# A change to a kernel

A Trainium2 kernel in Tile for eight cores. Each change is traced through the code before it is run; then its result is given, and at the end why.

## The inputs

From the reference program:

~~~python
D_MODEL = 2048
BATCH = 1
SEQ = 256
DEPTH = 1
MEM_LEN = 256
HEAD_DIM = 128
CONV_WIDTH = D_MODEL // 2
ATTN_WIDTH = D_MODEL - CONV_WIDTH
N_ATTN_HEADS = ATTN_WIDTH // HEAD_DIM
CONV_KERNEL = 31
MOBA_BLOCK = 256
MOBA_TOPK = 3
MOBA_Q_CHUNK = 16
N_XATTN_HEADS = 4
XATTN_HEAD_DIM = 128
XATTN_WIDTH = N_XATTN_HEADS * XATTN_HEAD_DIM
D_FF = 5632
ROPE_THETA = 10000.0
RMS_EPS = 1e-6
LN_EPS = 1e-5
FFN_RES_SCALE = 0.5
IN_PROJ_WIDTH = 2 * CONV_WIDTH + 3 * ATTN_WIDTH
NEG_INF = -1e30
kernel_name = 'hybrid_conformer_moba_macaron_layer'
_drawn_inputs = setup_float32
def setup_float32(seed: int = 0) -> dict:
    key = jax.random.key(0)
    ks = jax.random.split(key, 26)
    L = DEPTH
    def w(k, shape, fan_in):
        return jax.random.normal(k, shape, jnp.float32) * (fan_in ** -0.5)
    def gain(k, n):
        return 1.0 + 0.05 * jax.random.normal(k, (L, n), jnp.float32)
    def small(k, shape):
        return 0.02 * jax.random.normal(k, shape, jnp.float32)
    return {
        'x': jax.random.normal(ks[0], (BATCH, SEQ, D_MODEL), jnp.float32),
        'mem': jax.random.normal(ks[1], (BATCH, MEM_LEN, D_MODEL), jnp.float32),
        'ffn1_pre_g': gain(ks[2], D_MODEL),
        'ffn1_w_gu': w(ks[3], (L, D_MODEL, 2 * D_FF), D_MODEL),
        'ffn1_w_down': w(ks[4], (L, D_FF, D_MODEL), D_FF),
        'ffn1_post_g': gain(ks[5], D_MODEL),
        'mix_pre_g': gain(ks[6], D_MODEL),
        'w_in': w(ks[7], (L, D_MODEL, IN_PROJ_WIDTH), D_MODEL),
        'conv_w_dw': w(ks[8], (L, CONV_KERNEL, CONV_WIDTH), CONV_KERNEL),
        'conv_b_dw': small(ks[9], (L, CONV_WIDTH)),
        'conv_ln_g': gain(ks[10], CONV_WIDTH),
        'conv_ln_b': small(ks[11], (L, CONV_WIDTH)),
        'w_out': w(ks[12], (L, CONV_WIDTH + ATTN_WIDTH, D_MODEL), CONV_WIDTH + ATTN_WIDTH),
        'mix_post_g': gain(ks[13], D_MODEL),
        'xattn_pre_g': gain(ks[14], D_MODEL),
        'mem_g': gain(ks[15], D_MODEL),
        'xattn_w_q': w(ks[16], (L, D_MODEL, XATTN_WIDTH), D_MODEL),
        'xattn_w_kv': w(ks[17], (L, D_MODEL, 2 * XATTN_WIDTH), D_MODEL),
        'xattn_w_o': w(ks[18], (L, XATTN_WIDTH, D_MODEL), XATTN_WIDTH),
        'xattn_post_g': gain(ks[19], D_MODEL),
        'ffn2_pre_g': gain(ks[20], D_MODEL),
        'ffn2_w_gu': w(ks[21], (L, D_MODEL, 2 * D_FF), D_MODEL),
        'ffn2_w_down': w(ks[22], (L, D_FF, D_MODEL), D_FF),
        'ffn2_post_g': gain(ks[23], D_MODEL),
    }
def setup_float32(seed=0):
    import zlib
    import numpy as np
    out = dict(_drawn_inputs(seed))
    spreads = {}
    factors = {'conv_ln_b': 4.165, 'ffn2_pre_g': 2.994, 'ffn2_post_g': 4.301}
    for name, (base, spread) in spreads.items():
        noise = np.random.default_rng([zlib.crc32(name.encode()), seed]).standard_normal(out[name].shape)
        drawn = base * np.exp(spread * noise) if base else spread * noise
        out[name] = __import__('jax').numpy.asarray(drawn.astype(out[name].dtype))
    for name, factor in factors.items():
        out[name] = (out[name] * factor).astype(out[name].dtype)
    return out
def setup_inputs():
    return {k: jnp.asarray(v).astype(jnp.bfloat16) for k, v in setup_float32(0).items()}
~~~

## The kernel

This version passes the check below. Parts that the changes do not touch are left out, as marked.

~~~python
import numpy as np
import concourse.bass as bass
from concourse import mybir
from concourse.masks import make_identity
ALL = ("core_a", "core_b", "hbm")
P = 128
NCH = 16
FF = 704
BF = mybir.dt.bfloat16
F32 = mybir.dt.float32
AF = mybir.ActivationFunctionType
OP = mybir.AluOpType
AX = mybir.AxisListType
GROUPS = [list(range(8))]
WINDOW = 3
def input_shard_spec():
    return {
        "ffn1_w_down": (None, ALL, None),
        "ffn2_w_down": (None, ALL, None),
        "conv_w_dw": (None, None, ALL),
        "conv_b_dw": (None, ALL),
        "conv_ln_g": (None, ALL),
        "conv_ln_b": (None, ALL),
        "xattn_w_kv": (None, None, ALL),
    }
def _rope_tables():
    inv = 1.0 / (10000.0 ** (np.arange(0, 128, 2, dtype=np.float32) / np.float32(128)))
    ang = np.arange(256, dtype=np.float32)[:, None] * inv[None, :].astype(np.float32)
    c, s = np.cos(ang).T.astype(np.float32), np.sin(ang).T.astype(np.float32)
    t = np.zeros((128, 2, 256), np.float32)
    t[:64, 0], t[64:, 0] = c, c
    t[:64, 1], t[64:, 1] = s, -s
    return t
def kernel(tc, ins, outs):
    nc = tc.nc
    out = outs[0]
    PE, ACT, DVE, POOL, SP = nc.tensor, nc.scalar, nc.vector, nc.gpsimd, nc.sync
    pid = SP.partition_id()
    rope_dram = nc.inline_tensor(_rope_tables(), "rope_tables")
    SYNC = mybir.DependencyInfo(mybir.DependencyClass.Sync, mybir.DependencyReason.DATA)
    import contextlib
    with contextlib.ExitStack() as es:
        pool = es.enter_context(tc.sbuf_pool(name="per", bufs=1))
        tmp = es.enter_context(tc.sbuf_pool(name="tmp", bufs=1))
        pp = es.enter_context(tc.psum_pool(name="pp", bufs=1))
        def T(shape, dt, name, **k):
            return pool.tile(shape, dt, name=name, **k)
        def PS(shape, dt=F32, tag="big"):
            return pp.tile(shape, dt, name="ps_" + tag, tag=tag, bufs={"big": 6, "sm": 2}[tag])
# ... lines 50 to 52 left out
        def S(t, fn):
            plan.append((t, len(plan), fn))
        def run_plan():
            for _, _, fn in sorted(plan, key=lambda e: e[:2]):
                fn()
            plan.clear()
        def L(dst, src, window=WINDOW):
            d = SP.dma_start(out=dst, in_=src)
            if hold:
                tc.add_manual_dep(d.ins, hold.pop().ins.name, SYNC, reason="pace")
            if len(loads) >= window:
                tc.add_manual_dep(d.ins, loads[-window].ins.name, SYNC, reason="pace")
            loads.append(d)
        g1a = T([16, P], BF, "g1a")
        ACT.dma_start(out=g1a[:], in_=ins["ffn1_pre_g"][0].rearrange("(c p) -> c p", p=P))
        xT = T([P, NCH, 256], BF, "xT", tag="xT")
# ... lines 69 to 74 left out
        def gu_tiles(n):
            w = ins[f"ffn{n}_w_gu"][0].rearrange("k (two n) -> k two n", two=2)
            ts = []
            for c in range(NCH):
                t = T([P, 2, FF], BF, f"wgu_{n}_{c}", tag=f"wgu{c}")
                L(t[:], w[c * P:(c + 1) * P, :, bass.ds(pid * FF, FF)], WINDOW)
                ts.append(t)
            return ts
# ... lines 83 to 96 left out
        hT = T([P, 6, 256], BF, "hT")
# ... lines 98 to 108 left out
        wina = [T([P, 4, 3, P], BF, f"win{g}", tag=f"win{g}") for g in range(4)]
        def Lwin(ts, s0, s1):
            for g in range(4):
                for s in range(s0, s1):
                    L(ts[g][:, :, s - s0, :], win_d[g * 512:(g + 1) * 512, s, bass.ds(pid * P, P)].rearrange("(c p) n -> p c n", p=P), 4)
# ... lines 114 to 131 left out
        def Lxo(q):
            for s in range(2):
                L(wxo[q][:, s * 1024:(s + 1) * 1024], wxo_d[:, q, s * 1024:(s + 1) * 1024], 4)
# ... lines 135 to 141 left out
        ident = T([P, P], BF, "ident")
# ... lines 143 to 169 left out
        def bc_tok(g, n=16):
            return g.unsqueeze(2).broadcast_to([P, NCH, n])
        def bc_chunk(r):
            return r.unsqueeze(1).broadcast_to([P, NCH, 16])
        def rows_T(rows, g, dst, q, tag="sm"):
            pt = PS([P, 4, 256], BF, tag)
            for j in range(4):
                c = q * 4 + j
                for h in range(2):
                    PE.transpose(pt[:, j, h * P:(h + 1) * P], rows[h][:, c * P:(c + 1) * P], ident[:])
            for j in range(4):
                c = q * 4 + j
                if j % 2:
                    ACT.activation(dst[:, c, :], pt[:, j, :], AF.Copy, scale=g[:, c:c + 1])
                else:
                    DVE.tensor_scalar(dst[:, c, :], pt[:, j, :], g[:, c:c + 1], None, op0=OP.mult)
        def rows_rms(rows, rB, h, t):
            def squares():
                ss = tmp.tile([P, 2], F32, name="ss", bufs=2)
                for q in range(2):
                    s = slice(q * 1024, (q + 1) * 1024)
                    junk = tmp.tile([P, 1024], BF, name="junk", tag="gl_s", bufs=2)
# ... lines 192 to 195 left out
                st = tmp.tile([P, 1], F32, name="sst", bufs=2)
                DVE.tensor_tensor(st[:], ss[:, 0:1], ss[:, 1:2], op=OP.add)
                rs = tmp.tile([P, 1], F32, name="rs1", bufs=2)
                ACT.activation(rs[:], st[:], AF.Ln, bias=eps_r[:], scale=1.0 / 2048)
                ACT.activation(rs[:], rs[:], AF.Exp, scale=-0.5)
                dg = tmp.tile([P, P], F32, name="dgr", bufs=2)
                DVE.tensor_scalar(dg[:], ident[:], rs[:], None, op0=OP.mult)
                S_[h] = dg
            def spread():
                pr = PS([P, P], F32, "sm")
                PE.matmul(pr[:], lhsT=ones_f[:], rhs=S_[h][:], start=True, stop=True)
                DVE.tensor_copy(rB[:, h * P:(h + 1) * P], pr[:])
            S_ = [None, None]
            S(t, squares)
            S(t + 6, spread)
        def sigmoid(e, g):
            ACT.activation(e, g, AF.Exp, scale=-1.0)
            ACT.activation(e, e, AF.Ln, bias=1.0)
            ACT.activation(e, e, AF.Exp, scale=-1.0)
        class GateUp:
            def __init__(self, w, rhs, rB, h):
                self.w, self.rhs, self.rB, self.h = w, rhs, rB, h
                self.banks = [PS([P, 2, 2, P]) for _ in range(3)]
                self.started = set()
            def mm(self, j, c):
                r = self.banks[j // 2][:, j % 2]
                w = self.w
                if j < 5:
                    for u in range(2):
                        st = j // 2 not in self.started
                        self.started.add(j // 2)
                        PE.matmul(r[:, u, :], lhsT=w[c][:, u, j * P:(j + 1) * P], rhs=self.rhs(c), start=st, stop=(c == NCH - 1), skip_group_check=True)
                else:
                    assert 2 in self.started
                    for u in range(2):
                        PE.matmul(r[u * 64:(u + 1) * 64, 0, :], lhsT=w[c][:, u, 640:704], rhs=self.rhs(c), start=False, stop=(c == NCH - 1), skip_group_check=True, tile_position=(0, u * 64))
            def k_major(self, c):
                for j in (4, 0, 1, 2, 3):
                    self.mm(j, c)
            def m_major(self, c0, ts):
                for t, b in zip(ts, (2, 0, 1)):
                    def step(b=b):
                        for j in (2 * b, 2 * b + 1):
                            for c in range(0 if j == 5 else c0, NCH):
                                self.mm(j, c)
                        self.evac(b)
                    S(t, step)
            def evac(self, b):
                r = self.banks[b]
                gs = tmp.tile([P, 2, 2, P], F32, name="gl_s", tag="gl_s", bufs=2)
                gc = tmp.tile([P, 2, P], F32, name="gl_g", bufs=2)
                e = tmp.tile([P, 2, P], F32, name="gl_e", bufs=2)
                cols = slice(self.h * P, (self.h + 1) * P)
                hTb = hT[:, 2 * b:2 * b + 2, cols]
                rB = self.rB
                if b < 2:
                    DVE.tensor_tensor(gs[:].rearrange("p a b t -> p (a b) t"), r[:].rearrange("p a b t -> p (a b) t"), rB.unsqueeze(1).broadcast_to([P, 4, P]), op=OP.mult)
                    DVE.tensor_scalar(gc[:], gs[:, :, 0, :], -40.0, None, op0=OP.max)
                    sigmoid(e[:], gc[:])
                    flush()
                    DVE.tensor_tensor(gs[:, :, 1, :], gc[:], gs[:, :, 1, :], op=OP.mult)
                    fins.append(lambda: DVE.tensor_tensor(hTb, gs[:, :, 1, :], e[:], op=OP.mult))
                else:
                    DVE.tensor_tensor(gs[:, 0], r[:, 0], rB.unsqueeze(1).broadcast_to([P, 2, P]), op=OP.mult)
                    DVE.tensor_tensor(gs[:, 1, 0, :], r[:, 1, 0, :], rB, op=OP.mult)
                    DVE.tensor_scalar(gc[:, 0, :], gs[:, 0, 0, :], -40.0, None, op0=OP.max)
                    DVE.tensor_scalar(gc[64:128, 1, :], gs[0:64, 1, 0, :], -40.0, None, op0=OP.max)
                    sigmoid(e[:, 0, :], gc[:, 0, :])
                    sigmoid(e[64:128, 1, :], gc[64:128, 1, :])
                    flush()
                    DVE.tensor_tensor(gs[:, 0, 1, :], gc[:, 0, :], gs[:, 0, 1, :], op=OP.mult)
                    DVE.tensor_tensor(gs[64:128, 1, 1, :], gc[64:128, 1, :], gs[64:128, 1, 0, :], op=OP.mult)
                    def fin():
                        DVE.tensor_tensor(hTb[:, 0, :], gs[:, 0, 1, :], e[:, 0, :], op=OP.mult)
                        DVE.tensor_tensor(hTb[64:128, 1, :], gs[64:128, 1, 1, :], e[64:128, 1, :], op=OP.mult)
                    fins.append(fin)
        fins = []
        def flush():
            while fins:
                fins.pop(0)()
        Y = [None, None]
        def new_Y(h, nm):
            Y[h] = T([P, 8, NCH, 16], BF, f"Y{h}_{nm}", tag=f"Y{h}")
            return Y[h]
        evac_flip = [0]
        def evac_Y(y, m0, ps, on=None):
            o = y[:, :, m0:m0 + 4, :].rearrange("p s m t -> p m s t")
            i = ps[:].rearrange("p (m s t) -> p m s t", m=4, s=8)
            evac_flip[0] ^= 1
            if on == "dve" or on is None and evac_flip[0]:
                DVE.tensor_copy(o, i)
            else:
                ACT.copy(o, i)
        def down(w, hT, h, y, t, tag="big", on=None, t_last=None, order=(4, 5, 0, 1, 2, 3)):
            def group(q, ks):
                for j in range(4):
                    m = q * 4 + j
                    for k in ks:
                        PE.matmul(pd[q][:, j * P:(j + 1) * P], lhsT=w[k][:, m * P:(m + 1) * P], rhs=hT[:, k, h * P:(h + 1) * P],
                                  start=(j == 0 and k == order[0]), stop=(k == order[-1]), skip_group_check=True)
            pd = [None] * 4
            def early(q):
                pd[q] = PS([P, 512], F32, tag)
                group(q, order[:4])
            def late(q):
                group(q, order[4:])
                evac_Y(y(), q * 4, pd[q], on)
            def whole(q):
                pd[q] = PS([P, 512], F32, tag)
                group(q, order)
                evac_Y(y(), q * 4, pd[q], "dve" if t_last and q == 3 else on)
            S(t, lambda: early(0))
            S(t + 1.0, lambda: early(1))
            S(t + 2.1, lambda: late(0))
            S(t + 2.6, lambda: late(1))
            S(t + 3.2, lambda: whole(2))
            S(t_last or t + 4.8, lambda: whole(3))
        def reduce_scatter(h, y, nm):
            R = T([P, NCH, 16], BF, f"R{h}_{nm}", tag=f"R{h}")
            with tc.collective(replica_groups=GROUPS, shared_outs=[R[:].rearrange("p c t -> p (c t)")], shared_ins=[y[:].rearrange("p s c t -> p s (c t)")], sems=1, stream=f"s{h}") as cc:
                src, dst = y[:].rearrange("p s c t -> p s (c t)"), R[:].rearrange("p c t -> p (c t)")
                inc = cc.remote_dma_broadcast_einops(dst, src, remote_sem=cc.sems[0], reduce="R p S n -> S p n", op=OP.add)
                cc.wait_inc(cc.sems[0], inc, acquire=[dst], acquire_for_writing=[src])
            return R
        def all_gather(h, u, nm, rv=None):
            U = T([P, 8, NCH, 16], BF, f"U{h}_{nm}", tag=f"U{h}")
            dst, src = U[:].rearrange("p r c t -> p r (c t)"), u[:].rearrange("p c t -> p (c t)")
            if rv is None:
                with tc.collective(replica_groups=GROUPS, shared_outs=[dst], sems=1, stream=f"s{h}") as cc:
                    inc = cc.remote_dma_broadcast_einops(dst, src, remote_sem=cc.sems[0], repeat="R p n -> S p R n")
# ... lines 326 to 334 left out
        class Stats:
            def __init__(self, h):
                self.h = h
            def squares(self, v):
                self.sq = tmp.tile([P, NCH, 16], BF, name=f"st_sq{self.h}")
                sq_ins.append(ACT.activation(self.sq[:], v, AF.Square))
            def sums(self):
                self.ps = PS([P, 16], F32, "sm")
                for c in range(NCH):
                    PE.matmul(self.ps[:], lhsT=ones_d[:], rhs=self.sq[:, c, :], start=(c == 0), stop=(c == NCH - 1))
            def rsqrt(self):
                self.sums()
                r = tmp.tile([P, 16], F32, name=f"st_r{self.h}", bufs=2)
                ACT.activation(r[:], self.ps[:], AF.Ln, bias=eps_r[:])
                ACT.activation(r[:], r[:], AF.Exp, scale=-0.5)
                self.r = r
        def post_norm(y, gname, hprev, nm, h, t, done, pre=None):
            st = Stats(h)
            def first():
                st.squares(y())
                st.t1 = tmp.tile([P, NCH, 16], F32, name=f"pn_t1{h}", tag=f"wa{h}")
                DVE.tensor_tensor(st.t1[:], y(), bc_tok(GV[gname]), op=OP.mult)
            def last():
                hn = T([P, NCH, 16], F32, f"hres{h}_{nm}", tag=f"hres{h}_{'ab'[ord(nm) % 2]}")
                t2 = tmp.tile([P, NCH, 16], F32, name=f"pn_t2{h}", tag=f"wb{h}")
                DVE.tensor_tensor(t2[:], st.t1[:], bc_chunk(st.r[:]), op=OP.mult)
                DVE.tensor_tensor(hn[:], t2[:], hprev(), op=OP.add)
                u = None
                if pre is not None:
                    u = tmp.tile([P, NCH, 16], BF, name=f"pr_u{h}")
                    DVE.tensor_tensor(u[:], hn[:], bc_tok(GV[pre]), op=OP.mult)
                done(hn, u)
# ... lines 367 to 369 left out
        def pre_scale(v, h, t, done):
            st = Stats(h)
            S(t, lambda: st.squares(v()))
            S(t + 0.5, st.rsqrt)
            S(t + 0.9, lambda: done(st.r))
# ... lines 375 to 379 left out
        gA = GateUp(wgu1, lambda c: xT[:, c, 0:P], rBx[:, 0:P], 0)
        gB = GateUp(wgu1, lambda c: xT[:, c, P:256], rBx[:, P:256], 1)
        tk = 7.3
        def K(g, c):
            nonlocal tk
            S(tk, lambda: g.k_major(c))
            tk += 0.66
        nb = 0
        for c in range(12):
            K(gA, c)
            if c % 3 != 2:
                K(gB, nb)
                nb += 1
        for c in range(nb, 11):
            K(gB, c)
        gA.m_major(12, (23.6, 25.5, 26.6))
        gB.m_major(11, (27.7, 29.7, 37.5))
        S(30.5, flush)
        S(38.3, flush)
        gT = T([P, 8, NCH], F32, "gT")
        g2T = T([P, 64], F32, "g2T")
        GV = {v: gT[:, i, :] for i, v in enumerate(vecs)}
# ... lines 402 to 404 left out
        def gains():
            pst = PS([P, P], BF, "sm")
            PE.transpose(pst[:], g1[:], ident[:])
            DVE.tensor_copy(gT[:].rearrange("p a b -> p (a b)"), pst[:])
            for i in (1, 7):
                DVE.tensor_scalar(gT[:, i, :], gT[:, i, :], 0.5, None, op0=OP.mult)
            pst = PS([P, 64], BF, "sm")
            PE.transpose(pst[:], g2[:], ident[0:64, 0:64])
            DVE.tensor_copy(g2T[:], pst[:])
        S(17, gains)
        def diags():
            for k in range(31):
                DVE.tensor_scalar(diag[:, k, :], ident[:], g2T[:, 16 + k:17 + k], None, op0=OP.mult)
        S(18.5, diags)
        h0 = [T([P, NCH, 16], F32, f"h0_{h}", tag=f"hres{h}_a") for h in range(2)]
        def own_rows():
            pt = PS([P, NCH, 32], BF, "sm")
            for c in range(NCH):
                PE.transpose(pt[:, c, :], xo[:, c * P:(c + 1) * P], ident[0:32, 0:32])
            for h in range(2):
                DVE.tensor_copy(h0[h][:], pt[:, :, h * 16:(h + 1) * 16])
        S(38.7, own_rows)
        h1, h2, h3 = [None, None], [None, None], [None, None]
        U1, U2 = [None, None], [None, None]
        Rs = [None, None]
        uu, rr_ = [None, None], [None, None]
        def ffn_down(w, hT, h, t, tag, nm, t_last=None):
            S(t - 0.01, lambda: new_Y(h, nm))
            down(w, hT, h, lambda: Y[h], t, tag, "act" if tag == "sm" else None, t_last)
            def rs():
                Rs[h] = reduce_scatter(h, Y[h], nm)
            S(t_last + 0.5 if t_last else t + 6.6, rs)
        def into_mixer(h, t):
            def done(hn, u):
                h1[h], uu[h] = hn, u
            post_norm(lambda: Rs[h][:], "ffn1_post_g", lambda: h0[h][:], "1", h, t, done, "mix_pre_g")
            def ag(r):
                U1[h] = all_gather(h, uu[h], "m", r)
            pre_scale(lambda: h1[h][:], h, t + 2.0, ag)
        ffn_down(wd1, hT, 0, 31.0, "sm", "f1")
        ffn_down(wd1, hT, 1, 38.8, "big", "f1", 46.5)
        S(47.0, lambda: L(wd5[64:128, :], ins["ffn2_w_down"][0, 640:704, :]))
        into_mixer(0, 45.0)
        into_mixer(1, 59.4)
        ybuf = T([P, 30 + 256], BF, "ybuf")
# ... lines 450 to 455 left out
        MIX = ("wc0", "wc8", "glu", "wq0", "cv0", "cv1", "wq8", "co", "cs", "sh", "wq12", "rope", "sc", "sm", "n1", "sm2", "pT", "n2", "val", "wo1", "n3", "wo2", "rs")
        def mixer(h, t):
# ... lines 458 to 460 left out
            def ht(shape, dt, name, tag=None):
                c_[name] = tmp.tile(shape, dt, name=f"{name}{h}", tag=f"{tag or name}{h}")
                return c_[name]
            def win_conv(c0):
                if c0 == 0:
                    c_["psG"] = PS([P, 2, P])
                for c in range(c0, c0 + 8):
                    for s in (1, 0):
                        PE.matmul(c_["psG"][:, s, :], lhsT=winc[c // 4][:, c % 4, s, :], rhs=U1[h][0][:, :, c, :], start=(c == 0 and s == 1), stop=(c == NCH - 1), skip_group_check=True)
            def win_qkv(c0, n=8):
                if c0 == 0:
                    c_["psA"] = PS([P, 3, P])
                for c in range(c0, c0 + n):
                    for s in (0, 1, 2):
                        PE.matmul(c_["psA"][:, s, :], lhsT=wina[c // 4][:, c % 4, s, :], rhs=U1[h][0][:, :, c, :], start=(c == 0 and s == 0), stop=(c == NCH - 1), skip_group_check=True)
            def conv_glu():
                rB = U1[h][1]
                gs = ht([P, 2, P], F32, "cv_s", "wa")
                DVE.tensor_tensor(gs[:], c_["psG"][:], rB.unsqueeze(1).broadcast_to([P, 2, P]), op=OP.mult)
                gc = ht([P, P], F32, "cv_g")
                DVE.tensor_scalar(gc[:], gs[:, 1, :], -40.0, None, op0=OP.max)
                sigmoid(gc[:], gc[:])
                rr = ht([P, 2, P], F32, "rr", "wb")
                DVE.tensor_tensor(rr[:], rope[:, :, t0:t0 + P], rB.unsqueeze(1).broadcast_to([P, 2, P]), op=OP.mult)
                DVE.tensor_tensor(ybuf[:, 30 + t0:30 + t0 + P], gc[:], gs[:, 0, :], op=OP.mult)
            def conv(k0, k1):
                if k0 == 0:
                    c_["pc"] = PS([P, P])
                for k in range(k0, k1):
                    PE.matmul(c_["pc"][:], lhsT=diag[:, k, :], rhs=ybuf[:, t0 + k:t0 + k + P], start=(k == 0), stop=(k == 30))
            def roping():
                psA, rr = c_["psA"], c_["rr"]
                m1 = ht([P, 2, P], F32, "rp1", "wc")
                DVE.tensor_tensor(m1[:], psA[:, 0:2, :], rr[:, 0:1, :].broadcast_to([P, 2, P]), op=OP.mult)
                m2 = ht([P, 2, P], F32, "rp2")
                for a, b in ((0, 64), (64, 0)):
                    DVE.tensor_tensor(m2[a:a + 64], psA[b:b + 64, 0:2, :], rr[b:b + 64, 1:2, :].broadcast_to([64, 2, P]), op=OP.mult)
                DVE.tensor_tensor(qT[:, t0:t0 + P], m1[:, 0, :], m2[:, 0, :], op=OP.add)
                DVE.tensor_tensor(kT[:, t0:t0 + P], m1[:, 1, :], m2[:, 1, :], op=OP.add)
                DVE.tensor_tensor(ht([P, P], BF, "vT")[:], psA[:, 2, :], U1[h][1], op=OP.mult)
            def conv_out():
                yc = ht([P, 2, P], F32, "yc")
                ACT.activation(yc[:, 1, :], c_["pc"][:], AF.Square, bias=conv_b)
                ACT.activation(yc[:, 0, :], c_["pc"][:], AF.Identity, bias=conv_b)
            nk = (h + 1) * P
            def scores():
                c_["pS"] = PS([P, nk])
                PE.matmul(c_["pS"][:], lhsT=qT[:, t0:t0 + P], rhs=kT[:, 0:nk], start=True, stop=False, skip_group_check=True)
                PE.matmul(c_["pS"][:, t0:t0 + P], lhsT=ident[:], rhs=mask[:], start=False, stop=True, skip_group_check=True)
                c_["pv"] = PS([P, P], BF, "sm")
                PE.transpose(c_["pv"][:], c_["vT"][:], ident[:])
                ACT.copy(Vn[:, h, :], c_["pv"][:])
            def conv_stats():
                c_["pstat"] = PS([1, 256], F32)
                PE.matmul(c_["pstat"][:], lhsT=ones_f[:, 0:1], rhs=c_["yc"][:].rearrange("p a b -> p (a b)"), start=True, stop=True)
            def share_stats():
                stl = T([1, 256], F32, f"stl{h}")
                ACT.copy(stl[:], c_["pstat"][:])
                c_["ST"] = ST = T([8, 256], F32, f"ST{h}")
                with tc.collective(replica_groups=GROUPS, shared_outs=[ST[:]], sems=1, stream=f"s{h}") as cc:
                    inc = cc.remote_dma_broadcast_einops(ST[:], stl[:], remote_sem=cc.sems[0], repeat="R p n -> S (R p) n")
                    cc.wait_inc(cc.sems[0], inc, acquire=[ST[:]])
            def softmax():
                pS = c_["pS"]
                mx = ht([P, 1], F32, "mx")
                DVE.reduce_max(mx[:], pS[:], axis=AX.X)
                nb = ht([P, 1], F32, "nb")
                DVE.tensor_scalar(nb[:], mx[:], -scale, None, op0=OP.mult)
                ACT.activation(ht([P, nk], F32, "prb", "wb")[:], pS[:], AF.Exp, bias=nb[:], scale=scale, accum_out=ht([P, 1], F32, "sm_")[:])
            def softmax2():
                rc = ht([P, 1], F32, "rc")
                DVE.reciprocal(rc[:], c_["sm_"][:])
                DVE.tensor_scalar(ht([P, nk], BF, "pnb")[:], c_["prb"][:], rc[:], None, op0=OP.mult)
            def probs_T():
                c_["pT"] = pT = PS([P, 2, P], BF, "sm")
                for b in range(h + 1):
                    PE.transpose(pT[:, b, :], c_["pnb"][:, b * P:(b + 1) * P], ident[:])
                DVE.tensor_copy(ht([P, 2, P], BF, "pTs")[:, 0:h + 1, :], pT[:, 0:h + 1, :])
            def values():
                pO = PS([P, P])
                for b in range(h + 1):
                    PE.matmul(pO[:], lhsT=Vn[:, b, :], rhs=c_["pTs"][:, b, :], start=(b == 0), stop=(b == h))
                ACT.copy(mixT[h][:, 1, :], pO[:])
# ... lines 544 to 556 left out
            def norm2():
                xc, var = c_["lnxc"], c_["lnvar"]
                DVE.tensor_tensor(xc[:], xc[:], var[:], op=OP.mult)
                DVE.tensor_scalar(xc[:], xc[:], ln_b, -40.0, op0=OP.add, op1=OP.max)
                sigmoid(var[:], xc[:])
            def norm3():
                DVE.tensor_tensor(mixT[h][:, 0, :], c_["lnxc"][:], c_["lnvar"][:], op=OP.mult)
            pw = [None] * 4
            def wout(q, ss):
                if 1 in ss:
                    pw[q] = PS([P, 512])
                for s in ss:
                    for j in range(4):
                        m = q * 4 + j
                        PE.matmul(pw[q][:, j * P:(j + 1) * P], lhsT=wo[:, s, m * P:(m + 1) * P], rhs=mixT[h][:, s, :], start=(j == 0 and s == 1), stop=(s == 0), skip_group_check=True)
                if 0 in ss:
                    evac_Y(Y[h], q * 4, pw[q])
            def rs():
                Rs[h] = reduce_scatter(h, Y[h], "m")
            S(t["wc0"], lambda: win_conv(0))
            S(t["wc8"], lambda: win_conv(8))
            S(t["wq0"], lambda: win_qkv(0))
            S(t["glu"], conv_glu)
            S(t["cv0"], lambda: conv(0, 16))
            S(t["cv1"], lambda: conv(16, 31))
            S(t["wq8"], lambda: win_qkv(8, 4))
            S(t["co"], conv_out)
            S(t["cs"], conv_stats)
            S(t["sh"], share_stats)
            S(t["wq12"], lambda: win_qkv(12, 4))
            S(t["rope"], roping)
            S(t["sc"], scores)
            S(t["sm"], softmax)
            S(t["n1"], norm)
            S(t["sm2"], softmax2)
            S(t["pT"], probs_T)
            S(t["n2"], norm2)
            S(t["val"], values)
            S(t["wo1"] - 0.1, lambda: new_Y(h, "m"))
            for q in range(2):
                S(t["wo1"] + q * 0.2, lambda q=q: wout(q, (1,)))
            S(t["n3"], norm3)
            for q in range(2):
                S(t["wo2"] + q * 0.2, lambda q=q: wout(q, (0,)))
            for q in range(2, 4):
                S(t["wo2"] + 0.1 + q * 0.2, lambda q=q: wout(q, (1, 0)))
            S(t["rs"], rs)
        MT = T([P, 8, NCH, 32], BF, "MT", tag="xin")
        KV = T([P, 8, 256], BF, "KV")
        Vx = T([P, 2, 4, P], BF, "Vx")
        mT = T([P, NCH, 32], BF, "mT")
        def memory(t, tkv, tvt):
            c_ = {}
            def squares():
                c_["ss"] = ss = tmp.tile([32, 1], F32, name="mss")
                junk = tmp.tile([P, 1024], BF, name="junk", tag="gl_s", bufs=2)
                c_["sb"] = sb = tmp.tile([32, 1], F32, name="msb")
                ACT.activation(junk[0:32, :], mo[:, 0:1024], AF.Square, accum_out=ss[:])
                junk = tmp.tile([P, 1024], BF, name="junk", tag="gl_s", bufs=2)
                DVE.scalar_tensor_tensor(junk[0:32, :], mo[:, 1024:2048], 1.0, mo[:, 1024:2048], op0=OP.mult, op1=OP.mult, accum_out=sb[:])
                DVE.tensor_tensor(ss[:], ss[:], sb[:], op=OP.add)
                ACT.activation(ss[:], ss[:], AF.Ln, bias=eps_r[0:32, :], scale=1.0 / 2048)
                ACT.activation(ss[:], ss[:], AF.Exp, scale=-0.5)
                DVE.tensor_scalar(mo[:, 0:1024], mo[:, 0:1024], ss[:], None, op0=OP.mult)
                ACT.activation(mo[:, 1024:2048], mo[:, 1024:2048], AF.Copy, scale=ss[:])
            def turn():
                pt = PS([P, NCH, 32], BF, "sm")
                for c in range(NCH):
                    PE.transpose(pt[:, c, :], mo[:, c * P:(c + 1) * P], ident[0:32, 0:32])
                DVE.tensor_tensor(mT[:], pt[:], GV["mem_g"].unsqueeze(2).broadcast_to([P, NCH, 32]), op=OP.mult)
                dst, src = MT[:].rearrange("p r c t -> p r (c t)"), mT[:].rearrange("p c t -> p (c t)")
                with tc.collective(replica_groups=GROUPS, shared_outs=[dst], sems=1, stream="k") as cc:
                    inc = cc.remote_dma_broadcast_einops(dst, src, remote_sem=cc.sems[0], repeat="R p n -> S p R n")
                    cc.wait_inc(cc.sems[0], inc, acquire=[dst])
            def kv(c0, n):
                if c0 == 0:
                    c_["psk"] = PS([P, 256], F32)
                psk = c_["psk"]
                for c in range(c0, c0 + n):
                    PE.matmul(psk[:], lhsT=wkv[:, c, :], rhs=MT[:, :, c, :], start=(c == 0), stop=(c == NCH - 1))
                if c0 + n < NCH:
                    return
                kvo = T([P, 256], BF, "kvo")
                DVE.tensor_copy(kvo[:], psk[:])
                with tc.collective(replica_groups=GROUPS, shared_outs=[KV[:]], sems=1, stream="k") as cc:
                    inc = cc.remote_dma_broadcast_einops(KV[:], kvo[:], remote_sem=cc.sems[0], repeat="R p n -> S p R n")
                    cc.wait_inc(cc.sems[0], inc, acquire=[KV[:]])
            def vt():
                for mb in range(2):
                    pv = PS([P, 4, P], BF, "sm")
                    for a in range(4):
                        PE.transpose(pv[:, a, :], KV[:, 4 + a, mb * P:(mb + 1) * P], ident[:])
                    DVE.tensor_copy(Vx[:, mb], pv[:])
            S(t, squares)
            S(t + 31.6, turn)
            for t, c0, n in tkv:
                S(t, lambda c0=c0, n=n: kv(c0, n))
            S(tvt, vt)
        def xattn(h, t):
            c_ = {}
            def ht(shape, dt, name, tag=None):
                c_[name] = tmp.tile(shape, dt, name=f"{name}{h}", tag=f"{tag or name}{h}")
                return c_[name]
            def done(hn, u):
                h2[h], uu[h] = hn, u
            def setr(r):
                rr_[h] = r
            post_norm(lambda: Rs[h][:], "mix_post_g", lambda: h1[h][:], "2", h, t, done, "xattn_pre_g")
            pre_scale(lambda: h2[h][:], h, t + 1.9, setr)
            def queries(as_):
                if 0 in as_:
                    c_["pq"] = PS([P, 4, 16])
                for a in as_:
                    for c in range(NCH):
                        PE.matmul(c_["pq"][:, a, :], lhsT=wqt[c][:, a * P:(a + 1) * P], rhs=uu[h][:, c, :], start=(a == 0 and c == 0), stop=(c == NCH - 1), skip_group_check=True)
            def scores():
                q = ht([P, 4, 32], BF, "xq")
                DVE.memset(q[:], 0.0)
                DVE.tensor_tensor(q[:, :, 0:16], c_["pq"][:], rr_[h][:].unsqueeze(1).broadcast_to([P, 4, 16]), op=OP.mult)
                c_["pS"] = pS = PS([P, 256])
                for a in range(4):
                    PE.matmul(pS[a * 32:(a + 1) * 32, :], lhsT=q[:, a, :], rhs=KV[:, a, :], start=True, stop=True, tile_position=(0, a * 32), skip_group_check=True)
            def softmax():
                pS = c_["pS"]
                mx = ht([P, 1], F32, "xmx")
                DVE.reduce_max(mx[:], pS[:], axis=AX.X)
                nb = ht([P, 1], F32, "xnb")
                DVE.tensor_scalar(nb[:], mx[:], -scale, None, op0=OP.mult)
                pr = ht([P, 256], F32, "xpr", "wa")
                sm = ht([P, 1], F32, "xsm")
                ACT.activation(pr[:], pS[:], AF.Exp, bias=nb[:], scale=scale, accum_out=sm[:])
                rc = ht([P, 1], F32, "xrc")
                DVE.reciprocal(rc[:], sm[:])
                DVE.tensor_scalar(ht([P, 256], BF, "xpn")[:], pr[:], rc[:], None, op0=OP.mult)
            def probs_T():
                pT = PS([P, 2, P], BF, "sm")
                for b in range(2):
                    PE.transpose(pT[:, b, :], c_["xpn"][:, b * P:(b + 1) * P], ident[:])
                DVE.tensor_copy(ht([P, 2, P], BF, "xpTs")[:], pT[:])
            def values():
                pO = PS([P, 4, 16], F32, "sm")
                first = True
                for a in range(4):
                    for b in range(2):
                        PE.matmul(pO[:, a, :], lhsT=Vx[:, b, a, :], rhs=c_["xpTs"][:, b, a * 32:a * 32 + 16], start=first, stop=(b == 1), skip_group_check=True)
                        first = False
                DVE.tensor_copy(ht([P, 4, 16], BF, "xo_")[:], pO[:])
            def project():
                c_["py"] = py = PS([P, NCH, 16], F32)
                first = True
                for m in range(NCH):
                    for a in range(4):
                        PE.matmul(py[:, m, :], lhsT=wxo[a][:, m * P:(m + 1) * P], rhs=c_["xo_"][:, a, :], start=first, stop=(a == 3), skip_group_check=True)
                        first = False
            def done3(hn, u):
                h3[h], uu[h] = hn, u
            def ag(r):
                U2[h] = all_gather(h, uu[h], "f2", r)
            S(t + 2.0, lambda: queries((0, 1)))
            S(t + 2.7, lambda: queries((2, 3)))
            S(t + 4.2, scores)
            S(t + 5.0, softmax)
            S(t + 6.4, probs_T)
            S(t + 7.0, values)
            S(t + 7.5, project)
            post_norm(lambda: c_["py"][:], "xattn_post_g", lambda: h2[h][:], "3", h, t + 9.3, done3, "ffn2_pre_g")
# ... lines 723 to 727 left out
        def load_ffn2():
            hold.append(sq_ins[-1])
            wgu2.extend(gu_tiles(2))
            wd2.extend(dn_tiles(2))
        S(72.81, load_ffn2)
        xattn(1, 93.5)
        def ffn2_up(h, t):
            c_ = {}
            def start():
                U, rB = U2[h]
                g = c_["g"] = GateUp(wgu2, lambda c: U[:, :, c, :], rB, h)
                tail.mm, tail.evac = g.mm, g.evac
            tail = GateUp.__new__(GateUp)
            S(t - 0.01, start)
            for c in range(8):
                S(t + c * 0.66, lambda c=c: c_["g"].k_major(c))
            tail.m_major(8, (t + 5.3, t + 7.8, t + 10.0))
            S(t + 12.5, flush)
        of2 = T([P, 2, 2048], BF, "of2", tag="xin")
        def finish(h, t):
            c_ = {}
            def done(hn, u):
                c_["ub"] = ub = tmp.tile([P, NCH, 16], BF, name=f"pr_u{h}")
                DVE.tensor_copy(ub[:], hn[:])
            post_norm(lambda: Rs[h][:], "ffn2_post_g", lambda: h3[h][:], "4", h, t, done)
            def ag():
                c_["U"] = all_gather(h, c_["ub"], "fin")
            def back():
                c_["Uc"] = Uc = T([P, NCH, 8, 16], BF, f"Uc{h}", tag=f"Y{h}")
                DVE.tensor_copy(Uc[:], c_["U"][:].rearrange("p r c t -> p c r t"))
                of = of2[:, h, :]
                for q in range(4):
                    pt = PS([P, 4, P], BF, "sm")
                    for j in range(4):
                        PE.transpose(pt[:, j, :], Uc[:, q * 4 + j].rearrange("p r t -> p (r t)"), ident[:])
                    if q % 2:
                        ACT.copy(of[:, q * 512:(q + 1) * 512], pt[:].rearrange("p a b -> p (a b)"))
                    else:
                        DVE.tensor_copy(of[:, q * 512:(q + 1) * 512], pt[:].rearrange("p a b -> p (a b)"))
                SP.dma_start(out=out[0, h * P:(h + 1) * P, :], in_=of)
            S(t + 2.2, ag)
            S(t + 5.0, back)
        ffn2_up(0, 86.7)
        ffn_down(wd2, hT, 0, 100.0, "big", "f2")
        ffn2_up(1, 106.5)
        ffn_down(wd2, hT, 1, 120.0, "big", "f2")
        finish(0, 112.0)
        finish(1, 132.0)
# ... lines 776 to 778 left out
~~~

## The check

Each version is built for the chip and then run in the instruction-level simulator with its race detector on. The run must end, and the outputs must be finite and agree with the reference within bounds. A version can fail by a data race, a semaphore race, a deadlock, NaN or inf, wrong values, a read of memory that it has not written, or a refusal by the build. The simulator fills memory that was never written with NaN and refuses most reads of bytes that still belong to an earlier tile. Tile gives a tile its slot at its first write; tiles of one tag take their slots in the order in which the code first writes them, while other ready work may be reordered; a deadlock over slots is found when the kernel is built. The race detector takes semaphore waits and drains, with what follows from them, as order. Queue order serves between TensorE's matmuls and transposes, except in the row-tile case below; on another engine it does not order a compute instruction's write after an earlier compute instruction's read, whatever the distance. It also counts as data races, when nothing orders them, two engines on one PSUM bank and 32-partition quadrant, reads included; two matmuls from different row tiles of one tiling mode into one bank and quadrant; and two Pool instructions in which different Q7 cores both read or both write the same 16 partitions, the cores being counted from each operand's start partition. A wait on an engine's compute instruction covers its earlier compute instructions. Most reads of SBUF or PSUM bytes last written under another tensor's name are refused, padding included.

## Change 1, to the kernel above

~~~diff
--- before.py
+++ after.py
@@ -217,6 +217,7 @@
                 self.w, self.rhs, self.rB, self.h = w, rhs, rB, h
                 self.banks = [PS([P, 2, 2, P]) for _ in range(3)]
                 self.started = set()
+                self.fin = {}
             def mm(self, j, c):
                 r = self.banks[j // 2][:, j % 2]
                 w = self.w
@@ -232,14 +233,15 @@
             def k_major(self, c):
                 for j in (4, 0, 1, 2, 3):
                     self.mm(j, c)
-            def m_major(self, c0, ts):
-                for t, b in zip(ts, (2, 0, 1)):
-                    def step(b=b):
-                        for j in (2 * b, 2 * b + 1):
+            def m_major(self, c0, ts, t_end, dt=0.003):
+                for i, (t, b) in enumerate(zip(ts, (2, 0, 1))):
+                    for j in (2 * b, 2 * b + 1):
+                        def step(j=j):
                             for c in range(0 if j == 5 else c0, NCH):
                                 self.mm(j, c)
-                        self.evac(b)
-                    S(t, step)
+                        S(t + (j % 2) * dt / 3, step)
+                    S(t + dt, lambda b=b: self.evac(b))
+                    S(ts[i + 1] + dt + 0.001 if i < 2 else t_end, lambda b=b: self.fin[b]())
             def evac(self, b):
                 r = self.banks[b]
                 gs = tmp.tile([P, 2, 2, P], F32, name="gl_s", tag="gl_s", bufs=2)
@@ -252,9 +254,8 @@
                     DVE.tensor_tensor(gs[:].rearrange("p a b t -> p (a b) t"), r[:].rearrange("p a b t -> p (a b) t"), rB.unsqueeze(1).broadcast_to([P, 4, P]), op=OP.mult)
                     DVE.tensor_scalar(gc[:], gs[:, :, 0, :], -40.0, None, op0=OP.max)
                     sigmoid(e[:], gc[:])
-                    flush()
                     DVE.tensor_tensor(gs[:, :, 1, :], gc[:], gs[:, :, 1, :], op=OP.mult)
-                    fins.append(lambda: DVE.tensor_tensor(hTb, gs[:, :, 1, :], e[:], op=OP.mult))
+                    self.fin[b] = lambda: DVE.tensor_tensor(hTb, gs[:, :, 1, :], e[:], op=OP.mult)
                 else:
                     DVE.tensor_tensor(gs[:, 0], r[:, 0], rB.unsqueeze(1).broadcast_to([P, 2, P]), op=OP.mult)
                     DVE.tensor_tensor(gs[:, 1, 0, :], r[:, 1, 0, :], rB, op=OP.mult)
@@ -262,31 +263,24 @@
                     DVE.tensor_scalar(gc[64:128, 1, :], gs[0:64, 1, 0, :], -40.0, None, op0=OP.max)
                     sigmoid(e[:, 0, :], gc[:, 0, :])
                     sigmoid(e[64:128, 1, :], gc[64:128, 1, :])
-                    flush()
                     DVE.tensor_tensor(gs[:, 0, 1, :], gc[:, 0, :], gs[:, 0, 1, :], op=OP.mult)
                     DVE.tensor_tensor(gs[64:128, 1, 1, :], gc[64:128, 1, :], gs[64:128, 1, 0, :], op=OP.mult)
                     def fin():
                         DVE.tensor_tensor(hTb[:, 0, :], gs[:, 0, 1, :], e[:, 0, :], op=OP.mult)
                         DVE.tensor_tensor(hTb[64:128, 1, :], gs[64:128, 1, 1, :], e[64:128, 1, :], op=OP.mult)
-                    fins.append(fin)
-        fins = []
-        def flush():
-            while fins:
-                fins.pop(0)()
+                    self.fin[b] = fin
         Y = [None, None]
         def new_Y(h, nm):
             Y[h] = T([P, 8, NCH, 16], BF, f"Y{h}_{nm}", tag=f"Y{h}")
             return Y[h]
-        evac_flip = [0]
         def evac_Y(y, m0, ps, on=None):
             o = y[:, :, m0:m0 + 4, :].rearrange("p s m t -> p m s t")
             i = ps[:].rearrange("p (m s t) -> p m s t", m=4, s=8)
-            evac_flip[0] ^= 1
-            if on == "dve" or on is None and evac_flip[0]:
+            if on == "dve" or on is None and m0 % 8 == 0:
                 DVE.tensor_copy(o, i)
             else:
                 ACT.copy(o, i)
-        def down(w, hT, h, y, t, tag="big", on=None, t_last=None, order=(4, 5, 0, 1, 2, 3)):
+        def down(w, hT, h, y, t, nm, tag="big", on=None, t_last=None, order=(4, 5, 0, 1, 2, 3)):
             def group(q, ks):
                 for j in range(4):
                     m = q * 4 + j
@@ -295,21 +289,25 @@
                                   start=(j == 0 and k == order[0]), stop=(k == order[-1]), skip_group_check=True)
             pd = [None] * 4
             def early(q):
+                if q == 0:
+                    new_Y(h, nm)
                 pd[q] = PS([P, 512], F32, tag)
                 group(q, order[:4])
-            def late(q):
-                group(q, order[4:])
-                evac_Y(y(), q * 4, pd[q], on)
             def whole(q):
                 pd[q] = PS([P, 512], F32, tag)
                 group(q, order)
+            def ev(q):
                 evac_Y(y(), q * 4, pd[q], "dve" if t_last and q == 3 else on)
             S(t, lambda: early(0))
             S(t + 1.0, lambda: early(1))
-            S(t + 2.1, lambda: late(0))
-            S(t + 2.6, lambda: late(1))
+            S(t + 2.1, lambda: group(0, order[4:]))
+            S(t + 2.101, lambda: ev(0))
+            S(t + 2.6, lambda: group(1, order[4:]))
+            S(t + 2.601, lambda: ev(1))
             S(t + 3.2, lambda: whole(2))
+            S(t + 3.201, lambda: ev(2))
             S(t_last or t + 4.8, lambda: whole(3))
+            S((t_last or t + 4.8) + 0.001, lambda: ev(3))
         def reduce_scatter(h, y, nm):
             R = T([P, NCH, 16], BF, f"R{h}_{nm}", tag=f"R{h}")
             with tc.collective(replica_groups=GROUPS, shared_outs=[R[:].rearrange("p c t -> p (c t)")], shared_ins=[y[:].rearrange("p s c t -> p s (c t)")], sems=1, stream=f"s{h}") as cc:
@@ -392,10 +390,8 @@
                 nb += 1
         for c in range(nb, 11):
             K(gB, c)
-        gA.m_major(12, (23.6, 25.5, 26.6))
-        gB.m_major(11, (27.7, 29.7, 37.5))
-        S(30.5, flush)
-        S(38.3, flush)
+        gA.m_major(12, (23.6, 25.5, 26.6), 27.704)
+        gB.m_major(11, (27.7, 29.7, 37.5), 38.3)
         gT = T([P, 8, NCH], F32, "gT")
         g2T = T([P, 64], F32, "g2T")
         GV = {v: gT[:, i, :] for i, v in enumerate(vecs)}
@@ -429,8 +425,7 @@
         Rs = [None, None]
         uu, rr_ = [None, None], [None, None]
         def ffn_down(w, hT, h, t, tag, nm, t_last=None):
-            S(t - 0.01, lambda: new_Y(h, nm))
-            down(w, hT, h, lambda: Y[h], t, tag, "act" if tag == "sm" else None, t_last)
+            down(w, hT, h, lambda: Y[h], t, nm, tag, "act" if tag == "sm" else None, t_last)
             def rs():
                 Rs[h] = reduce_scatter(h, Y[h], nm)
             S(t_last + 0.5 if t_last else t + 6.6, rs)
@@ -482,7 +477,8 @@
                 sigmoid(gc[:], gc[:])
                 rr = ht([P, 2, P], F32, "rr", "wb")
                 DVE.tensor_tensor(rr[:], rope[:, :, t0:t0 + P], rB.unsqueeze(1).broadcast_to([P, 2, P]), op=OP.mult)
-                DVE.tensor_tensor(ybuf[:, 30 + t0:30 + t0 + P], gc[:], gs[:, 0, :], op=OP.mult)
+            def conv_in():
+                DVE.tensor_tensor(ybuf[:, 30 + t0:30 + t0 + P], c_["cv_g"][:], c_["cv_s"][:, 0, :], op=OP.mult)
             def conv(k0, k1):
                 if k0 == 0:
                     c_["pc"] = PS([P, P])
@@ -507,6 +503,7 @@
                 c_["pS"] = PS([P, nk])
                 PE.matmul(c_["pS"][:], lhsT=qT[:, t0:t0 + P], rhs=kT[:, 0:nk], start=True, stop=False, skip_group_check=True)
                 PE.matmul(c_["pS"][:, t0:t0 + P], lhsT=ident[:], rhs=mask[:], start=False, stop=True, skip_group_check=True)
+            def turn_v():
                 c_["pv"] = PS([P, P], BF, "sm")
                 PE.transpose(c_["pv"][:], c_["vT"][:], ident[:])
                 ACT.copy(Vn[:, h, :], c_["pv"][:])
@@ -564,19 +561,20 @@
             pw = [None] * 4
             def wout(q, ss):
                 if 1 in ss:
+                    if q == 0:
+                        new_Y(h, "m")
                     pw[q] = PS([P, 512])
                 for s in ss:
                     for j in range(4):
                         m = q * 4 + j
                         PE.matmul(pw[q][:, j * P:(j + 1) * P], lhsT=wo[:, s, m * P:(m + 1) * P], rhs=mixT[h][:, s, :], start=(j == 0 and s == 1), stop=(s == 0), skip_group_check=True)
-                if 0 in ss:
-                    evac_Y(Y[h], q * 4, pw[q])
             def rs():
                 Rs[h] = reduce_scatter(h, Y[h], "m")
             S(t["wc0"], lambda: win_conv(0))
             S(t["wc8"], lambda: win_conv(8))
             S(t["wq0"], lambda: win_qkv(0))
             S(t["glu"], conv_glu)
+            S(t["glu"] + 0.001, conv_in)
             S(t["cv0"], lambda: conv(0, 16))
             S(t["cv1"], lambda: conv(16, 31))
             S(t["wq8"], lambda: win_qkv(8, 4))
@@ -586,20 +584,22 @@
             S(t["wq12"], lambda: win_qkv(12, 4))
             S(t["rope"], roping)
             S(t["sc"], scores)
+            S(t["sc"] + 0.001, turn_v)
             S(t["sm"], softmax)
             S(t["n1"], norm)
             S(t["sm2"], softmax2)
             S(t["pT"], probs_T)
             S(t["n2"], norm2)
             S(t["val"], values)
-            S(t["wo1"] - 0.1, lambda: new_Y(h, "m"))
             for q in range(2):
                 S(t["wo1"] + q * 0.2, lambda q=q: wout(q, (1,)))
             S(t["n3"], norm3)
             for q in range(2):
                 S(t["wo2"] + q * 0.2, lambda q=q: wout(q, (0,)))
+                S(t["wo2"] + q * 0.2 + 0.01, lambda q=q: evac_Y(Y[h], q * 4, pw[q]))
             for q in range(2, 4):
                 S(t["wo2"] + 0.1 + q * 0.2, lambda q=q: wout(q, (1, 0)))
+                S(t["wo2"] + 0.1 + q * 0.2 + 0.01, lambda q=q: evac_Y(Y[h], q * 4, pw[q]))
             S(t["rs"], rs)
         MT = T([P, 8, NCH, 32], BF, "MT", tag="xin")
         KV = T([P, 8, 256], BF, "KV")
@@ -634,8 +634,8 @@
                 psk = c_["psk"]
                 for c in range(c0, c0 + n):
                     PE.matmul(psk[:], lhsT=wkv[:, c, :], rhs=MT[:, :, c, :], start=(c == 0), stop=(c == NCH - 1))
-                if c0 + n < NCH:
-                    return
+            def kv_out():
+                psk = c_["psk"]
                 kvo = T([P, 256], BF, "kvo")
                 DVE.tensor_copy(kvo[:], psk[:])
                 with tc.collective(replica_groups=GROUPS, shared_outs=[KV[:]], sems=1, stream="k") as cc:
@@ -651,6 +651,7 @@
             S(t + 31.6, turn)
             for t, c0, n in tkv:
                 S(t, lambda c0=c0, n=n: kv(c0, n))
+            S(t + 0.001, kv_out)
             S(tvt, vt)
         def xattn(h, t):
             c_ = {}
@@ -666,12 +667,12 @@
             def queries(as_):
                 if 0 in as_:
                     c_["pq"] = PS([P, 4, 16])
+                    DVE.memset(ht([P, 4, 32], BF, "xq")[:], 0.0)
                 for a in as_:
                     for c in range(NCH):
                         PE.matmul(c_["pq"][:, a, :], lhsT=wqt[c][:, a * P:(a + 1) * P], rhs=uu[h][:, c, :], start=(a == 0 and c == 0), stop=(c == NCH - 1), skip_group_check=True)
             def scores():
-                q = ht([P, 4, 32], BF, "xq")
-                DVE.memset(q[:], 0.0)
+                q = c_["xq"]
                 DVE.tensor_tensor(q[:, :, 0:16], c_["pq"][:], rr_[h][:].unsqueeze(1).broadcast_to([P, 4, 16]), op=OP.mult)
                 c_["pS"] = pS = PS([P, 256])
                 for a in range(4):
@@ -685,9 +686,10 @@
                 pr = ht([P, 256], F32, "xpr", "wa")
                 sm = ht([P, 1], F32, "xsm")
                 ACT.activation(pr[:], pS[:], AF.Exp, bias=nb[:], scale=scale, accum_out=sm[:])
+            def softmax2():
                 rc = ht([P, 1], F32, "xrc")
-                DVE.reciprocal(rc[:], sm[:])
-                DVE.tensor_scalar(ht([P, 256], BF, "xpn")[:], pr[:], rc[:], None, op0=OP.mult)
+                DVE.reciprocal(rc[:], c_["xsm"][:])
+                DVE.tensor_scalar(ht([P, 256], BF, "xpn")[:], c_["xpr"][:], rc[:], None, op0=OP.mult)
             def probs_T():
                 pT = PS([P, 2, P], BF, "sm")
                 for b in range(2):
@@ -716,6 +718,7 @@
             S(t + 2.7, lambda: queries((2, 3)))
             S(t + 4.2, scores)
             S(t + 5.0, softmax)
+            S(t + 5.001, softmax2)
             S(t + 6.4, probs_T)
             S(t + 7.0, values)
             S(t + 7.5, project)
@@ -736,13 +739,16 @@
             def start():
                 U, rB = U2[h]
                 g = c_["g"] = GateUp(wgu2, lambda c: U[:, :, c, :], rB, h)
-                tail.mm, tail.evac = g.mm, g.evac
+                tail.mm, tail.evac, g.fin = g.mm, g.evac, tail.fin
             tail = GateUp.__new__(GateUp)
-            S(t - 0.01, start)
+            tail.fin = {}
+            def km(c):
+                if c == 0:
+                    start()
+                c_["g"].k_major(c)
             for c in range(8):
-                S(t + c * 0.66, lambda c=c: c_["g"].k_major(c))
-            tail.m_major(8, (t + 5.3, t + 7.8, t + 10.0))
-            S(t + 12.5, flush)
+                S(t + c * 0.66, lambda c=c: km(c))
+            tail.m_major(8, (t + 5.3, t + 7.8, t + 10.0), t + 12.5)
         of2 = T([P, 2, 2048], BF, "of2", tag="xin")
         def finish(h, t):
             c_ = {}
@@ -755,18 +761,23 @@
             def back():
                 c_["Uc"] = Uc = T([P, NCH, 8, 16], BF, f"Uc{h}", tag=f"Y{h}")
                 DVE.tensor_copy(Uc[:], c_["U"][:].rearrange("p r c t -> p c r t"))
-                of = of2[:, h, :]
-                for q in range(4):
-                    pt = PS([P, 4, P], BF, "sm")
-                    for j in range(4):
-                        PE.transpose(pt[:, j, :], Uc[:, q * 4 + j].rearrange("p r t -> p (r t)"), ident[:])
-                    if q % 2:
-                        ACT.copy(of[:, q * 512:(q + 1) * 512], pt[:].rearrange("p a b -> p (a b)"))
-                    else:
-                        DVE.tensor_copy(of[:, q * 512:(q + 1) * 512], pt[:].rearrange("p a b -> p (a b)"))
-                SP.dma_start(out=out[0, h * P:(h + 1) * P, :], in_=of)
+            def turn(q):
+                c_[q] = pt = PS([P, 4, P], BF, "sm")
+                for j in range(4):
+                    PE.transpose(pt[:, j, :], c_["Uc"][:, q * 4 + j].rearrange("p r t -> p (r t)"), ident[:])
+            def put(q):
+                of, pt = of2[:, h, :], c_[q]
+                if q % 2:
+                    ACT.copy(of[:, q * 512:(q + 1) * 512], pt[:].rearrange("p a b -> p (a b)"))
+                else:
+                    DVE.tensor_copy(of[:, q * 512:(q + 1) * 512], pt[:].rearrange("p a b -> p (a b)"))
+                if q == 3:
+                    SP.dma_start(out=out[0, h * P:(h + 1) * P, :], in_=of)
             S(t + 2.2, ag)
             S(t + 5.0, back)
+            for q in range(4):
+                S(t + 5.01 + q * 0.01, lambda q=q: turn(q))
+                S(t + 5.011 + q * 0.01, lambda q=q: put(q))
         ffn2_up(0, 86.7)
         ffn_down(wd2, hT, 0, 100.0, "big", "f2")
         ffn2_up(1, 106.5)
~~~

### Trace

1. Hunks in order.
   - `GateUp.__init__` gains `self.fin = {}`.
   - `m_major` splits each step into two j blocks, an evac block and a fin block (big banks, tags gl_s, gl_g, gl_e, and hT).
   - `evac` stores its closing multiply in `self.fin[b]`, and `fins`/`flush` are removed.
   - `evac_Y` picks its engine from `m0 % 8`.
   - `down` gains `nm`, calls `new_Y` in `early(0)` and puts evacuation in `ev`, 0.001 later (tags Y, big, sm).
   - gA and gB get `t_end` 27.704 and 38.3, and two flush entries go.
   - The mixer gains `conv_in`, `turn_v` and separate `evac_Y` entries after `wout`.
   - Memory gains `kv_out`.
   - xattn moves the xq allocation and memset into `queries` and adds `softmax2`.
   - `ffn2_up` calls `start` from `km(0)` and shares `tail.fin`.
   - `finish` splits `back` into `turn(q)` and `put(q)`.

2. Matmul order in `m_major`. For gA, b=2: j=4 at 23.6, j=5 at 23.601, evac at 23.603. Then b=0 gives j=0 at 25.5, j=1 at 25.501, evac at 25.503. Last, b=1 gives 26.6, 26.601, 26.603. `step(j=j)` and `lambda b=b` bind their own values. `assert 2 in self.started` holds for j=5, because j=4 ran in `k_major`. Each bank still gets `start` once, and the j=5 matmuls keep `start=False`. Columns 0 to 63 and 64 to 127 are the same column tiles as before. Both j blocks come before the evac, so all writes of a bank precede its read in the code.

3. Does every `self.fin[b]()` find an entry? gA fin2 runs at 25.5+0.004=25.504, after evac2 at 23.603; fin0 at 26.604, after evac0 at 25.503; fin1 at 27.704, after evac1 at 26.603. For gB: fin2 29.704, fin0 37.504, fin1 38.3; evacs 27.703, 29.703, 37.503. No key is missing.

4. Slots of gl_s (two). gA evac2 takes slot 0, evac0 slot 1, then fin2 is emitted. Evac1 reuses slot 0 after fin2. fin0 is at 26.604, and gB evac2 takes slot 1 at 27.703. gA fin1 is at 27.704, and gB evac0 takes slot 0 at 29.703. gB fin2 is at 29.704, and gB evac1 takes slot 1 at 37.503. The same count serves gl_g and gl_e. Each reuse in this chain follows the last reader of the old tile.

5. gB's fin0 moves from the old `S(30.5, flush)` to 37.504. Could another gl_s tile be first written in between? `memory` allocates two `junk` tiles with tag gl_s at its time t, and that call is in lines left out. Suppose it falls between 29.703 and 37.504. The first junk takes the slot that fin2 frees. The second junk waits for gB evac0's slot, which fin0 releases. fin0 is `DVE.tensor_tensor(hTb, gs[:, :, 1, :], e[:], op=OP.mult)`; its inputs come from evac0 alone and do not depend on the junk. First writes of one tag keep their order, but fin0 writes hT, not a new gl_s tile, so as ready work it may go ahead of the waiting write. Evac1's gs then waits for a junk, with no path back to fin0. No cycle closes, whatever t is.

6. hT readers. ffn_down(0) starts at 31.0, after gA's last fin at 27.704. ffn_down(1) starts at 38.8, after 38.3; its first chunks 4, 5, 0, 1 were written by fin2 and fin0. In the second FFN, t=86.7 gives fins at 94.504, 96.704 and 99.2, before 100.0. t=106.5 gives 114.304, 116.504 and 119.0, before 120.0. Every hT chunk is written before its read in code order, and Tile adds the semaphores.

7. `tail` is made by `__new__`, so `__init__` does not run. Does it have `fin`? `tail.fin = {}` runs while the plan is built; at t, `start` sets `g.fin = tail.fin`. `g.evac` writes `g.fin[b]`, the dictionary that tail's lambda reads. `c_["g"]` is set before `k_major(0)`, since `km` calls `start()` when c is 0. This closes.

8. `down`. `new_Y` runs in `early(0)` and `ev(0)` reads `Y[h]` at t+2.101, later. Entries run early0, early1, group0 last chunks at 2.1, ev0, group1 at 2.6, ev1, whole2 at 3.2, ev2, whole3, ev3. With tag sm and two banks, whole2 takes the bank that ev0 freed and whole3 the one that ev1 freed, so no wait points forward. The scatter is at t+6.6, or t_last+0.5, after ev3. `ev(3)` picks "dve" under the same condition as before.

9. With `on` None, `evac_Y` sees m0 of 0, 4, 8, 12: DVE, ACT, DVE, ACT. Both engines may read PSUM by the Trainium skill's PSUM page. Each group has its own bank, so the two engines read different banks; a bank's matmuls and its copy are ordered by Tile.

10. Mixer. `conv_in` reads `c_["cv_g"]` and `c_["cv_s"]`, names that `ht` stores in `conv_glu`. Its tags carry h, so the other half cannot take the slots. `rr` uses tag wb, not wa, so it does not wait for cv_s's slot. `turn_v` reads `c_["vT"]` from `roping`. The time tables are left out; MIX only lists cv0 after glu and val after sc, and the times decide. In `wout`, `new_Y` runs at wo1 with q=0, before any evac. Evacs are at wo2+0.01, 0.21, 0.51 and 0.71, each after its matmuls at wo2, 0.2, 0.5 and 0.7. `rs` must come after 0.71; its number is not printed.

11. Memory and xattn. `kv_out` runs at the last tkv time plus 0.001 and reads `c_["psk"]`, set when c0 is 0; the loop leaves t at the last entry. The early return it replaces allowed the copy only on the last chunk as well. xq's memset writes all of [P,4,32] in bf16 to SBUF; `scores` then overwrites columns 0 to 15, so the matmul reads no unwritten byte. `softmax2` reads xsm and xpr under the names `ht` recorded, written by the ACT exp. xpr sits in wa; the next wa tile of that h is at t+9.3 or later.

12. `finish`. `turn(q)` at t+5.01+0.01q fills 4·128·2=1024 bytes of a sm bank; `put(q)` 0.001 later empties it. So at most one such bank is pending, out of two. Uc is written at t+5.0. The DMA is issued in put(3), after four copies cover columns 0 to 2047. Tile orders the DMA after both engines' writes.

13. Removed names: printed lines after the change call neither `flush` nor `fins` nor `evac_flip`. The calls of `down` pass `nm` fifth, before `tag`, matching the signature. The forecast is a pass. The riskiest access is gB's fin0 reading its gl_s slot at 37.504; it closes because that multiply depends only on evac0. What remains open is the unprinted mixer times.

Verdict before the run: it passes the check (chance of passing: 83 in 100).

### Result

The version passed the check.

## Why change 1 passed

A near version deadlocked:

~~~text
concourse.bass_interp.DeadlockException: Deadlock detected!
Tile gl_s_846 (needed by I-849, InstTensorTensor from kernel.py::254) is waiting for a slot of tag 'gl_s' (without tag= or offset=, a tile's tag is its name) of pool 'tmp' (bufs=2); all of that tag's slots are held by gl_s_759, gl_s_811.
Tile wxoA_211 (needed by I-220, InstDMACopy from kernel.py::60) is waiting for a slot of tag 'xT' of pool 'per' (bufs=1); all of that tag's slots are held by xT_108.
If the tiles on a line above must be live at the same time, raise bufs= for their tag or give some of them another tag.
[cut]
~~~

From that version to this one:

~~~diff
--- before.py
+++ after.py
@@ -391,5 +391,5 @@
         for c in range(nb, 11):
             K(gB, c)
-        gA.m_major(12, (23.6, 25.5, 26.6), 30.5)
+        gA.m_major(12, (23.6, 25.5, 26.6), 27.704)
         gB.m_major(11, (27.7, 29.7, 37.5), 38.3)
         gT = T([P, 8, NCH], F32, "gT")
~~~

The place nearest to breaking is the two-slot tag `gl_s`. An evacuation's tile stays held until its closing multiply, which this change emits as a separate plan entry.

With `27.704`, the plan runs gB evac2 at 27.703, gA fin1 at 27.704 and gB evac0 at 29.703. One of the two slots is therefore free when gB evac0 first writes its `gs`. The line that keeps this is `gA.m_major(12, (23.6, 25.5, 26.6), 27.704)`. In the old kernel, `flush()` inside the next evac emitted fin1, so at most one multiply was pending.

The near version differs only in `30.5`. There gB evac0 at 29.703 finds gA evac1 unfinished (fin1 at 30.5) and gB evac2 unfinished (fin2 at 29.704). The message says `gl_s_846` waits while `gl_s_759` and `gl_s_811` hold all slots. By the hunk header `@@ -252,9 +254,8 @@`, line 254 is the first write of `gs` in the `b < 2` branch. Among the evacuations, gB evac0 is the only such write for which the plan has two multiplies pending, so these are gB evac0, gA evac1 and gB evac2.

The message and the plan order together give the deciding rule: with DVE kept in written order by `tc.manual_schedule`, a third `gl_s` tile emitted before either holder's last reader gets no slot. Both pending multiplies use only earlier results, yet neither freed a slot in time. The build did not move one forward, because DVE keeps the written order there. The build found the deadlock, so no program existed to reach a chip.

The trace in hindsight. Step 4 decided it: fin1 at 27.704 precedes gB evac0 at 29.703.

Step 5 is false in "as ready work it may go ahead of the waiting write". In the near version, gA fin1 and gB fin2 likewise needed only their own evacs, and the third tile still got no slot. Its "No cycle closes, whatever t is" falls too: a junk tile first written between 29.703 and 29.704 would find both slots held, by gB evac2 and gB evac0 (not run). Its "The second junk waits for gB evac0's slot" is also false: no line reads a junk tile, so once the first junk is written its slot is free for the second. Between 29.704 and 37.503 the junk tiles therefore need only the slot that fin2 freed. Step 13 closes its riskiest access with the same reasoning. It also miscounts: the call of `down` passes `nm` sixth, after `t`, not fifth; the order still matches the signature.

Steps 5, 8, 10 and 11 rested partly on left-out lines: the `memory` call, other sm users, the mixer times, and the wa tiles. The pass settles these for this schedule in the simulator only.

To carry over. When a tile's last reader is split off into a later plan entry, list first writes and last readers of its tag in plan order. Where `tc.manual_schedule` keeps an engine in written order, check that no first write on it comes while all `bufs` slots still await a reader emitted after it on that engine, even if that reader has its inputs.
